# PE clock warm-up at kernel start: operands, PSUM bank and semaphores of the dummy matmuls

A Trainium2 kernel in raw Bass, reviewed for correctness before it was run.

## The reference

~~~python
import math
import jax, jax.numpy as jnp
from jax import lax
import numpy as np
D_MODEL = 1024
BATCH = 1
SEQ = 512
DEPTH = 1
HEAD_DIM = 64
NSA_HEADS = 8
NSA_KV_GROUPS = 2
NSA_GROUP_SIZE = NSA_HEADS // NSA_KV_GROUPS
CMP_BLOCK = 32
CMP_STRIDE = 16
CMP_HIDDEN = 128
SEL_BLOCK = 64
SEL_TOP_N = 16
WINDOW = 512
Q_BLOCK = 128
FORCE_BONUS = 1.0e4
ROPE_THETA = 500000.0
ROPE_DIM = HEAD_DIM // 4
SGU_GROUPS = 4
SGU_CHUNK = 128
SGU_WIDTH = 512
SGU_GROUP_DIM = SGU_WIDTH // SGU_GROUPS
FFN_HIDDEN = -(-(8 * D_MODEL) // (3 * 256)) * 256
Q_WIDTH = NSA_HEADS * HEAD_DIM
KV_WIDTH = NSA_KV_GROUPS * HEAD_DIM
NSA_GATE_WIDTH = 3 * NSA_HEADS
MERGE_GATE_WIDTH = 2 * D_MODEL
IN_PROJ_WIDTH = Q_WIDTH + 6 * KV_WIDTH + NSA_GATE_WIDTH + 2 * SGU_WIDTH + MERGE_GATE_WIDTH
DEEPNORM_ALPHA = (2.0 * DEPTH) ** 0.25
DEEPNORM_BETA = (8.0 * DEPTH) ** -0.25
LN_EPS = 1e-5
NEG_INF = -1e30
kernel_name = "nsa_gmlp_hybrid_deepnorm"
def _split_points():
    sizes = [Q_WIDTH] + [KV_WIDTH] * 6 + [NSA_GATE_WIDTH, SGU_WIDTH, SGU_WIDTH, MERGE_GATE_WIDTH]
    return [int(v) for v in np.cumsum(sizes)[:-1]]
def layer_norm(x, g, b):
    xf = x.astype(jnp.float32)
    mu = jnp.mean(xf, axis=-1, keepdims=True)
    var = jnp.mean(jnp.square(xf - mu), axis=-1, keepdims=True)
    y = (xf - mu) * lax.rsqrt(var + LN_EPS) * g.astype(jnp.float32) + b.astype(jnp.float32)
    return y.astype(x.dtype)
def partial_rope(x, positions):
    half = ROPE_DIM // 2
    freqs = ROPE_THETA ** (-jnp.arange(half, dtype=jnp.float32) / half)
    ang = positions.astype(jnp.float32)[..., None] * freqs
    cos = jnp.cos(ang)[:, :, None, :]
    sin = jnp.sin(ang)[:, :, None, :]
    xr = x[..., :ROPE_DIM].astype(jnp.float32)
    x1, x2 = xr[..., :half], xr[..., half:]
    rot = jnp.concatenate([x1 * cos - x2 * sin, x2 * cos + x1 * sin], axis=-1).astype(x.dtype)
    return jnp.concatenate([rot, x[..., ROPE_DIM:]], axis=-1)
def masked_softmax(s, mask):
    s = jnp.where(mask, s.astype(jnp.float32), NEG_INF)
    p = jax.nn.softmax(s, axis=-1)
    return jnp.where(mask, p, 0.0)
def compress(tokens, pe, w1, w2):
    B, S, G, dh = tokens.shape
    c = tokens.reshape(B, S // CMP_STRIDE, CMP_STRIDE, G, dh)
    blocks = jnp.concatenate([c[:, :-1], c[:, 1:]], axis=2)
    blocks = blocks + pe[None, None, :, None, :]
    nc = blocks.shape[1]
    flat = blocks.transpose(0, 1, 3, 2, 4).reshape(B, nc, G, CMP_BLOCK * dh)
    return jax.nn.silu(flat @ w1) @ w2
def native_sparse_attention(q, k_cmp, v_cmp, k_sel, v_sel, k_win, v_win, gates,
                            pe_ck, w_ck1, w_ck2, pe_cv, w_cv1, w_cv2):
    B, S, H, dh = q.shape
    G, R = NSA_KV_GROUPS, NSA_GROUP_SIZE
    kc = compress(k_cmp, pe_ck, w_ck1, w_ck2)
    vc = compress(v_cmp, pe_cv, w_cv1, w_cv2)
    NC = kc.shape[1]
    NS = S // SEL_BLOCK
    n_sel = min(SEL_TOP_N, NS)
    NQ = S // Q_BLOCK
    cmp_end = jnp.arange(NC) * CMP_STRIDE + CMP_BLOCK - 1
    cs = jnp.arange(NC)[:, None] * CMP_STRIDE
    ss = jnp.arange(NS)[None, :] * SEL_BLOCK
    overlap = jnp.clip(jnp.minimum(cs + CMP_BLOCK, ss + SEL_BLOCK) - jnp.maximum(cs, ss), 0, None).astype(jnp.float32) / CMP_BLOCK
    ks_blocks = k_sel.reshape(B, NS, SEL_BLOCK, G, dh).transpose(0, 3, 1, 2, 4)
    vs_blocks = v_sel.reshape(B, NS, SEL_BLOCK, G, dh).transpose(0, 3, 1, 2, 4)
    kw_pad = jnp.pad(k_win, ((0, 0), (WINDOW, 0), (0, 0), (0, 0)))
    vw_pad = jnp.pad(v_win, ((0, 0), (WINDOW, 0), (0, 0), (0, 0)))
    b_idx = jnp.arange(B)[:, None, None, None]
    g_idx = jnp.arange(G)[None, :, None, None]
    scale = HEAD_DIM ** -0.5
    sel_j = jnp.arange(NS)
    def one_block(c):
        start = c * Q_BLOCK
        t = start + jnp.arange(Q_BLOCK)
        qb = lax.dynamic_slice_in_dim(q, start, Q_BLOCK, axis=1).reshape(B, Q_BLOCK, G, R, dh) * scale
        gb = lax.dynamic_slice_in_dim(gates, start, Q_BLOCK, axis=1).reshape(B, Q_BLOCK, G, R, 3)
        s_c = jnp.einsum('bqgrd,bngd->bgrqn', qb, kc)
        p_c = masked_softmax(s_c, cmp_end[None, :] <= t[:, None])
        o_cmp = jnp.einsum('bgrqn,bngd->bqgrd', p_c.astype(vc.dtype), vc)
        imp = jnp.einsum('bgrqn,nj->bgqj', p_c, overlap)
        cur = t // SEL_BLOCK
        valid = sel_j[None, :] <= cur[:, None]
        forced = (sel_j[None, :] == 0) | (sel_j[None, :] == cur[:, None]) | (sel_j[None, :] == cur[:, None] - 1)
        score = jnp.where(valid, imp + jnp.where(forced, FORCE_BONUS, 0.0), NEG_INF)
        top_val, top_idx = lax.top_k(score, n_sel)
        top_ok = top_val > 0.5 * NEG_INF
        gk = ks_blocks[b_idx, g_idx, top_idx]
        gv = vs_blocks[b_idx, g_idx, top_idx]
        kpos = top_idx[..., None] * SEL_BLOCK + jnp.arange(SEL_BLOCK)
        m_s = top_ok[..., None] & (kpos <= t[None, None, :, None, None])
        s_s = jnp.einsum('bqgrd,bgqnkd->bgrqnk', qb, gk).reshape(B, G, R, Q_BLOCK, n_sel * SEL_BLOCK)
        p_s = masked_softmax(s_s, m_s.reshape(B, G, 1, Q_BLOCK, n_sel * SEL_BLOCK))
        o_sel = jnp.einsum('bgrqm,bgqmd->bqgrd', p_s.astype(gv.dtype), gv.reshape(B, G, Q_BLOCK, n_sel * SEL_BLOCK, dh))
        kw = lax.dynamic_slice_in_dim(kw_pad, start, WINDOW + Q_BLOCK, axis=1)
        vw = lax.dynamic_slice_in_dim(vw_pad, start, WINDOW + Q_BLOCK, axis=1)
        wpos = start - WINDOW + jnp.arange(WINDOW + Q_BLOCK)
        m_w = (wpos[None, :] <= t[:, None]) & (wpos[None, :] > t[:, None] - WINDOW) & (wpos[None, :] >= 0)
        s_w = jnp.einsum('bqgrd,bkgd->bgrqk', qb, kw)
        p_w = masked_softmax(s_w, m_w)
        o_win = jnp.einsum('bgrqk,bkgd->bqgrd', p_w.astype(vw.dtype), vw)
        out = gb[..., 0:1] * o_cmp + gb[..., 1:2] * o_sel + gb[..., 2:3] * o_win
        return out.reshape(B, Q_BLOCK, H * dh)
    outs = lax.map(one_block, jnp.arange(NQ))
    return outs.transpose(1, 0, 2, 3).reshape(B, S, H * dh)
def spatial_gating(u, v, ln_g, ln_b, w_s, b_s):
    B, S, _ = u.shape
    u = jax.nn.gelu(u)
    v = layer_norm(jax.nn.gelu(v), ln_g, ln_b)
    vc = v.reshape(B, S // SGU_CHUNK, SGU_CHUNK, SGU_GROUPS, SGU_GROUP_DIM)
    causal = jnp.tril(jnp.ones((SGU_CHUNK, SGU_CHUNK), dtype=bool))
    w = jnp.where(causal, w_s, 0.0).astype(v.dtype)
    mixed = jnp.einsum('gts,bnsgc->bntgc', w, vc) + b_s.T[None, None, :, :, None]
    return u * mixed.reshape(B, S, SGU_WIDTH)
def setup_inputs(seed: int = 0) -> dict:
    key = jax.random.key(seed)
    ks = jax.random.split(key, 24)
    L = DEPTH
    def nrm(k, shape, scale):
        return jax.random.normal(k, shape, jnp.float32) * scale
    x = nrm(ks[0], (BATCH, SEQ, D_MODEL), 1.0)
    positions = jnp.arange(SEQ, dtype=jnp.int32)[None, :] + jax.random.randint(ks[1], (BATCH, 1), 0, 1024, dtype=jnp.int32)
    return {
        'x': x,
        'positions': positions,
        'w_in': nrm(ks[2], (L, D_MODEL, IN_PROJ_WIDTH), D_MODEL ** -0.5),
        'pe_ck': nrm(ks[3], (L, CMP_BLOCK, HEAD_DIM), 0.1),
        'w_ck1': nrm(ks[4], (L, CMP_BLOCK * HEAD_DIM, CMP_HIDDEN), (CMP_BLOCK * HEAD_DIM) ** -0.5),
        'w_ck2': nrm(ks[5], (L, CMP_HIDDEN, HEAD_DIM), CMP_HIDDEN ** -0.5),
        'pe_cv': nrm(ks[6], (L, CMP_BLOCK, HEAD_DIM), 0.1),
        'w_cv1': nrm(ks[7], (L, CMP_BLOCK * HEAD_DIM, CMP_HIDDEN), (CMP_BLOCK * HEAD_DIM) ** -0.5),
        'w_cv2': nrm(ks[8], (L, CMP_HIDDEN, HEAD_DIM), CMP_HIDDEN ** -0.5),
        'ln_sgu_g': 1.0 + nrm(ks[9], (L, SGU_WIDTH), 0.1),
        'ln_sgu_b': nrm(ks[10], (L, SGU_WIDTH), 0.1),
        'w_spatial': nrm(ks[11], (L, SGU_GROUPS, SGU_CHUNK, SGU_CHUNK), SGU_CHUNK ** -0.5),
        'b_spatial': 1.0 + nrm(ks[12], (L, SGU_GROUPS, SGU_CHUNK), 0.1),
        'w_branch_nsa': nrm(ks[13], (L, Q_WIDTH, D_MODEL), DEEPNORM_BETA * Q_WIDTH ** -0.5),
        'w_branch_sgu': nrm(ks[14], (L, SGU_WIDTH, D_MODEL), DEEPNORM_BETA * SGU_WIDTH ** -0.5),
        'w_out': nrm(ks[15], (L, D_MODEL, D_MODEL), DEEPNORM_BETA * D_MODEL ** -0.5),
        'ln1_g': 1.0 + nrm(ks[16], (L, D_MODEL), 0.1),
        'ln1_b': nrm(ks[17], (L, D_MODEL), 0.1),
        'w_ffn_gate': nrm(ks[18], (L, D_MODEL, FFN_HIDDEN), DEEPNORM_BETA * D_MODEL ** -0.5),
        'w_ffn_up': nrm(ks[19], (L, D_MODEL, FFN_HIDDEN), DEEPNORM_BETA * D_MODEL ** -0.5),
        'w_ffn_down': nrm(ks[20], (L, FFN_HIDDEN, D_MODEL), DEEPNORM_BETA * FFN_HIDDEN ** -0.5),
        'ln2_g': 1.0 + nrm(ks[21], (L, D_MODEL), 0.1),
        'ln2_b': nrm(ks[22], (L, D_MODEL), 0.1),
    }
def reference(x, positions, w_in, pe_ck, w_ck1, w_ck2, pe_cv, w_cv1, w_cv2, ln_sgu_g, ln_sgu_b,
              w_spatial, b_spatial, w_branch_nsa, w_branch_sgu, w_out, ln1_g, ln1_b,
              w_ffn_gate, w_ffn_up, w_ffn_down, ln2_g, ln2_b):
    B, S, _ = x.shape
    splits = _split_points()
    h = x
    for l in range(DEPTH):
        proj = h @ w_in[l]
        q, k_c, v_c, k_s, v_s, k_w, v_w, nsa_gl, u, v, merge_gl = jnp.split(proj, splits, axis=-1)
        q = partial_rope(q.reshape(B, S, NSA_HEADS, HEAD_DIM), positions)
        kv = lambda a: a.reshape(B, S, NSA_KV_GROUPS, HEAD_DIM)
        k_c = partial_rope(kv(k_c), positions)
        k_s = partial_rope(kv(k_s), positions)
        k_w = partial_rope(kv(k_w), positions)
        nsa_gates = jax.nn.sigmoid(nsa_gl).reshape(B, S, NSA_HEADS, 3)
        o_nsa = native_sparse_attention(q, k_c, kv(v_c), k_s, kv(v_s), k_w, kv(v_w), nsa_gates,
                                        pe_ck[l], w_ck1[l], w_ck2[l], pe_cv[l], w_cv1[l], w_cv2[l])
        o_sgu = spatial_gating(u, v, ln_sgu_g[l], ln_sgu_b[l], w_spatial[l], b_spatial[l])
        g_nsa, g_sgu = jnp.split(jax.nn.sigmoid(merge_gl), 2, axis=-1)
        merged = g_nsa * (o_nsa @ w_branch_nsa[l]) + g_sgu * (o_sgu @ w_branch_sgu[l])
        mix = merged @ w_out[l]
        h = layer_norm(DEEPNORM_ALPHA * h + mix, ln1_g[l], ln1_b[l])
        ffn = (jax.nn.silu(h @ w_ffn_gate[l]) * (h @ w_ffn_up[l])) @ w_ffn_down[l]
        h = layer_norm(DEEPNORM_ALPHA * h + ffn, ln2_g[l], ln2_b[l])
    return h
_drawn_inputs = setup_inputs
def setup_inputs(seed=0):
    import zlib
    import numpy as np
    out = dict(_drawn_inputs(seed))
    spreads = {}
    factors = {'pe_ck': 8.0,
     'w_ck1': 7.271,
     'w_ck2': 7.353,
     'pe_cv': 8.0,
     'w_cv1': 3.005,
     'ln_sgu_g': 7.799,
     'ln_sgu_b': 7.562,
     'b_spatial': 5.558}
    for name, (base, spread) in spreads.items():
        noise = np.random.default_rng([zlib.crc32(name.encode()), seed]).standard_normal(out[name].shape)
        drawn = base * np.exp(spread * noise) if base else spread * noise
        out[name] = __import__('jax').numpy.asarray(drawn.astype(out[name].dtype))
    for name, factor in factors.items():
        out[name] = (out[name] * factor).astype(out[name].dtype)
    return out
~~~

## The kernel before

This version passed the check below.

Parts that the change does not touch are left out, as marked.

~~~python
def build_layer(nc, T):
    import math
    from contextlib import ExitStack
    import numpy as np
    import concourse.bass as bass
    from concourse import mybir
    fp32 = mybir.dt.float32
    f32r = mybir.dt.float32r
    i32 = mybir.dt.int32
    ALU = mybir.AluOpType
    ACT = mybir.ActivationFunctionType
    AX = mybir.AxisListType
    ds = bass.ds
    P = 128
    SEQ, D = T["x"].shape[1:]
    MT = SEQ // P
    KD = D // P
    DH = 64
    G, R = 2, 4
    PAIRS = R
    NCB = 31
    NB = 32
    STRIDE, BLOCK = 16, 32
    SG = 512
    F = T["w_ffn_gate"].shape[2]
    FT = F // P
    HALF = 8
    SCALE = DH ** -0.5
    NEG = -1e30
    ALPHA = 2.0 ** 0.25
    EPS = 1e-5
    GATE_W = 3 * G * R
    C_Q, C_KVA, C_KVB = 0, 512, 1024
    N_KVB = 2 * P + GATE_W
    C_U = C_KVB + N_KVB
    C_V = C_U + SG
    C_MERGE = C_V + SG
    U_Q, U_KVA, U_KVB, U_V, U_U = 0, 2, 4, 6, 8
    U_CK, U_MERGE0, U_CV, U_MERGE1 = 10, 11, 12, 13
    U_FILL0 = 14
    N_MERGE = 2 * D // 256
    U_BRANCH = U_FILL0 + N_MERGE - 2
    U_OUT = U_BRANCH + 4
    U_FFN = U_OUT + 4
    U_DOWN = U_FFN + FT
    U_SEVEN = U_FFN + 4
    N_SEVEN = FT - 4
    N_DOWN = FT // 2
    TILE_ORDER = (0, 1, 3, 2)
    FILL_SHARE = {0: 1.0, 1: 1.1, 2: 1.0, 3: 1.1, -1: 0.95}
    FILL_BRANCH = {0: (2.6, 2.3, 1.8), 1: (2.5, 2.2, 2.0), 2: (2.75, 1.75, 2.2), 3: (2.75, 1.75, 2.2)}
    FILL_FIRST = 2
# ... lines 53 to 66 left out
    FREQ = [float(np.float32(500000.0 ** (-j / HALF))) for j in range(HALF)]
    MAGIC = 1.5 * 2.0 ** 23
# ... lines 69 to 71 left out
    PI_IN = 3.1415925
    with ExitStack() as ctx:
        def sb(name, shape, dt, scope=ctx):
            return scope.enter_context(nc.sbuf_tensor(name, shape, dt))
        def sem(name):
            return ctx.enter_context(nc.semaphore(name))
# ... lines 78 to 83 left out
        wh = sb("wh", [P, 2, 2048], f32r)
        wl = sb("wl", [P, 2, 2048], f32r)
        xh = sb("xh", [P, KD, SEQ], f32r)
        xl = sb("xl", [P, KD, SEQ], f32r)
        ath = sb("ath", [P, 4096], f32r)
        atl = sb("atl", [P, 4096], f32r)
        ident = sb("ident", [P, P], fp32)
        first = ExitStack()
        prob = sb("prob", [P, 2, G, SEQ], fp32, first)
# ... lines 93 to 174 left out
        HEAD_AT = (0, 2, 1, 3)
# ... lines 176 to 195 left out
        sgh = att(ath, 0, 2048).rearrange("p (k s) -> p k s", k=4)
        sgl = att(atl, 0, 2048).rearrange("p (k s) -> p k s", k=4)
        hth = ath[:, :].rearrange("p (k s) -> p k s", k=KD)
        htl = atl[:, :].rearrange("p (k s) -> p k s", k=KD)
        late_h, late_l = ath[:, 0:2048], atl[:, 0:2048]
        def raw_quads(b, ks, f):
            return stage[b][:, :].rearrange("p (k n) -> p k n", k=8)[:, ks, P * f:P * f + P]
        K0, K1, K01 = slice(0, 4), slice(4, 8), slice(0, 8)
        def quads(t, q, count=1):
            flat_t = t[:, :, :].rearrange("p a b -> p (a b)")
            return flat_t[:, 512 * q:512 * (q + count)].rearrange("p (k c) -> p k c", c=P)
        def spare_quad(t):
            return t[:, 1, 1536:2048]
        def h_quad(t, ks, half):
            return t[:, ks, 256 * half:256 * half + 256]
        def t_quad(t, q):
            return t[:, 2 * q:2 * q + 2, :].rearrange("p a b -> p (a b)").rearrange("p (k c) -> p k c", c=256)
        def t_raw_quad(q):
            return t_quad(fact, 1 + q // 2) if q % 2 else t_quad(mix, q // 2)
        ah = xh[:, :, :].rearrange("p (r f) s -> p r f s", f=2)
        al = xl[:, :, :].rearrange("p (r f) s -> p r f s", f=2)
        ps = ctx.enter_context(nc.psum_tensor("ps", [P, 8, 512], fp32))
        PT0, O0, M0 = 2, 4, 6
        ST_BANKS = (PT0, PT0 + 1, M0, M0 + 1)
        def ring(t, slot):
            return t[slot][:, :] if t is stage else t[:, slot, :]
        def w4(t, slot, n=512):
            return ring(t, slot)[:, 0:4 * n].rearrange("p (k n) -> p k n", k=4)
        def w8(t, slot):
            return ring(t, slot).rearrange("p (k n) -> p k n", k=8)
        def w2d(t, slot):
            return ring(t, slot).rearrange("p (f n) -> p f n", f=2)
        def w16(t, slot):
            return ring(t, slot).rearrange("p (j h) -> p j h", j=16)
        LATE = (96, -96)
        def arrived(u):
            if u < U_FILL0:
                return u % 2, 32 * (u // 2)
            if u <= U_BRANCH:
                return 0, 32 * (U_FILL0 // 2 - 1) + 32 * (u - U_FILL0 + 1)
            return u % 2, 32 * (u // 2) + LATE[u % 2]
        def late_count(u, slot):
            return 16 * (u - slot) + LATE[slot]
        w_arrived = [sem("w_arrived0"), sem("w_arrived1")]
        w_hi, w_lo, w_used = sem("w_hi"), sem("w_lo"), sem("w_used")
        quarter_hi, quarter_lo = sem("quarter_hi"), sem("quarter_lo")
        x_arrived = [sem(f"x_arrived{k}") for k in range(KD)]
        q_arrived = [sem(f"q_arrived{k}") for k in range(KD)]
        ident_ready = sem("ident_ready")
        small_arrived = sem("small_arrived")
        xt_hi, xt_lo = sem("xt_hi"), sem("xt_lo")
        rows_done = sem("rows_done")
        raw_act, raw_dve = sem("raw_act"), sem("raw_dve")
        pool_step, dve_step = sem("pool_step"), sem("dve_step")
        masks_ready, ang_ready, trig_ready = sem("masks_ready"), sem("ang_ready"), sem("trig_ready")
        roped = sem("roped")
        tr_done = sem("tr_done")
        tok_k, tok_v = sem("tok_k"), sem("tok_v")
        op_hi, op_lo = sem("op_hi"), sem("op_lo")
        flat_ok = sem("flat_ok")
        w2_hi, w2_lo = sem("w2_hi"), sem("w2_lo")
        hid_ok, hid_tr, hid_hi, hid_lo = sem("hid_ok"), sem("hid_tr"), sem("hid_hi"), sem("hid_lo")
        kz_zero, sct_done = sem("kz_zero"), sem("sct_done")
        sct_out = [sem("sct_out0"), sem("sct_out1")]
        cmp_done, cmp_hi, cmp_lo = sem("cmp_done"), sem("cmp_hi"), sem("cmp_lo")
        sc_done, sc_max, sc_exp, pcmp_ok = sem("sc_done"), sem("sc_max"), sem("sc_exp"), sem("pcmp_ok")
        gates_ok = sem("gates_ok")
        gelu_ok, vsq_in, vsq_ok, vln_ok = sem("gelu_ok"), sem("vsq_in"), sem("vsq_ok"), sem("vln_ok")
        vh_ok, vl_ok = sem("vh_ok"), sem("vl_ok")
        wt_hi, wt_lo = sem("wt_hi"), sem("wt_lo")
        mix_done, sgu_ok = sem("mix_done"), sem("sgu_ok")
        merge_half = sem("merge_half")
        part_hi, part_lo = sem("part_hi"), sem("part_lo")
        merge_out = sem("merge_out")
        s_done, s_max, s_exp, rinv_ok = sem("s_done"), sem("s_max"), sem("s_exp"), sem("rinv_ok")
        p_ok = [sem("p_ok0"), sem("p_ok1")]
        pt_done, pt_hi, pt_lo = sem("pt_done"), sem("pt_hi"), sem("pt_lo")
        ct_done, ct_hi, ct_lo = sem("ct_done"), sem("ct_hi"), sem("ct_lo")
        pv_done, o_hi, o_lo = sem("pv_done"), sem("o_hi"), sem("o_lo")
        o_top, o_end, vz_zero, vs_ok = sem("o_top"), sem("o_end"), sem("vz_zero"), sem("vs_ok")
        st_done, st_hi, st_lo = sem("st_done"), sem("st_hi"), sem("st_lo")
        sig_ok = sem("sig_ok")
        br_done, br_prod = sem("br_done"), sem("br_prod")
        mg_ok, mg_hi, mg_lo = sem("mg_ok"), sem("mg_hi"), sem("mg_lo")
        x2_arrived, ln_arrived = sem("x2_arrived"), sem("ln_arrived")
        var_ok, sq_ok = sem("var_ok"), sem("sq_ok")
        h_ok = [sem("h_ok0"), sem("h_ok1")]
        ht_done, ht_hi, ht_lo = sem("ht_done"), sem("ht_hi"), sem("ht_lo")
        ffn_half, silu_ok, fact_ok = sem("ffn_half"), sem("silu_ok"), sem("fact_ok")
        t_raw, t_hi, t_lo = sem("t_raw"), sem("t_hi"), sem("t_lo")
        mix_s1, mix_s2, mix_s3, mix_s4 = [sem(f"mix_s{k}") for k in range(1, 5)]
        quad_hi, quad_lo = sem("quad_hi"), sem("quad_lo")
        prod_done, prod_copy, prod_read, sum_ok = sem("prod_done"), sem("prod_copy"), sem("prod_read"), sem("sum_ok")
        tile0_hi, tile0_lo, tile0_used = sem("tile0_hi"), sem("tile0_lo"), sem("tile0_used")
        a_hi, a_lo = sem("a_hi"), sem("a_lo")
        second_neg, second_in = sem("second_neg"), sem("second_in")
        rows_out = sem("rows_out")
# ... lines 293 to 297 left out
        STEPS = [(qt, g, pr, br) for qt in TILE_ORDER for g in range(G) for pr in range(2) for br in range(3)]
        N_STEPS = len(STEPS)
        SOFT_STEPS = [a for a in range(N_STEPS) if STEPS[a][3] < 2]
        SOFT = {a: s for s, a in enumerate(SOFT_STEPS)}
        PT_BANKS = [0 if br == 2 else (qt + 2) // 2 for qt, g, pr, br in STEPS]
        PAIRED = [qt < 2 and br < 2 for qt, g, pr, br in STEPS]
        S_BEFORE = [sum(br == 0 or br == 1 and not PAIRED[j] for j, (_, _, _, br) in enumerate(STEPS[:a + 1]))
# ... lines 305 to 309 left out
        PT_BEFORE = [sum(PT_BANKS[:a]) for a in range(N_STEPS + 1)]
        CMP_BANK = ps[:, O0 + 1, 2 * P:3 * P]
        CMP_AT = {(4 if a == 2 else a + 1): a for a in range(N_STEPS) if STEPS[a][2:] == (0, 2)}
        N_FILL = N_MERGE - 2
        PIECES = N_FILL * 2 * KD
        share = [FILL_SHARE[STEPS[i][0] if i < N_STEPS else -1] * FILL_BRANCH[STEPS[min(i, N_STEPS - 1)][0]][i % 3] for i in range(N_STEPS + 3)]
        FILL_AT = [FILL_FIRST + round((PIECES - FILL_FIRST) * sum(share[:i]) / sum(share)) for i in range(N_STEPS + 4)]
        def fills_done(i):
            return FILL_AT[i] // KD
        QUARTERS = [[] for _ in range(N_STEPS + 3)]
# ... lines 320 to 335 left out
        def _(sp):
# ... lines 337 to 356 left out
            for dst, src in smalls:
                sp.dma_start(dst, src, allow_slow_non_contiguous=True).then_inc(small_arrived, 16)
            for kh in range(2):
                load(U_KVA + kh, kh, rows4(w_in_d, kh, kh, C_KVA, 512))
# ... lines 361 to 414 left out
        def _(pool):
            step = Steps(pool, pool_step)
            step(pool.memset(ident[:, :], 0.0))
            pool.affine_select(out=ident[:, :], in_=ident[:, :], compare_op=ALU.not_equal, fill=1.0, base=0,
                               pattern=[[-1, P]], channel_multiplier=1).then_inc(ident_ready, 1)
            step(pool.memset(cbias[:, :, :], 0.0))
            step(pool.memset(any_block[:, :], 1.0))
# ... lines 422 to 504 left out
            for i in range(N_STEPS + 3):
# ... lines 506 to 515 left out
                if i % 12 == 2 and 14 <= i < N_STEPS:
# ... lines 517 to 519 left out
                    pool.tensor_tensor(otl[:, :, P * qt:P * qt + P], otop[:, :, :], obot[:, :, :],
                                       ALU.add).then_inc(o_lo, 1)
            def mix_first(n, b, again=True):
                pool.wait_ge(w_arrived[b], late_count(n + U_SEVEN, b))
                if again:
# ... lines 525 to 555 left out
        def _(act):
# ... lines 557 to 575 left out
            def take_rows(c, dst, n, m):
                act.wait_ge(rows_done, 3 * c + m + 1)
                act.copy(dst[:, m, :], ps[:, m, 0:n]).then_inc(raw_act, 1)
            def chunk(u, c, dst, n, n_next=2048, both=True):
                split(u + 2, 0, n_next)
                for m in (0, 2):
# ... lines 582 to 665 left out
            split(U_MERGE1, 1)
            take_merge(1, U_MERGE0, True)
            hidden(1, U_CV)
            act.wait_ge(vln_ok, MT)
# ... lines 670 to 681 left out
            split(U_FILL0 + 1, 1)
            take_merge(3, U_MERGE1, True)
            act.wait_ge(sc_max, 1)
            act.activation(pc_flat, pc_flat, ACT.Exp).then_inc(sc_exp, 1)
# ... lines 686 to 836 left out
            hi(spare_quad(wh), fact[:, 0, :]).then_inc(tile0_hi, 1)
            seven(0, 0, begin=True)
            seven(1, 1)
            with act.Fori(1, N_SEVEN // 2 - 1) as j:
# ... lines 841 to 849 left out
            act.wait_ge(prod_done, 5 * n + 2)
            hi(wh[:, 0, 0:1024], stage[0][:, 0:1024]).then_inc(quad_hi, 1)
            act.wait_ge(prod_done, 5 * n + 3)
            hi(wh[:, 0, 1024:2048], stage[0][:, 1024:2048]).then_inc(w_hi, 1)
            hi(ah[:, 0, 1, :], fact[:, 1, :]).then_inc(a_hi, 1)
            act.wait_ge(tile0_used, 1)
            late_split(U_DOWN + 1, 1)
            act.wait_ge(fact_ok, FT)
            tiles_hi(1, 1)
            with act.Fori(0, (N_DOWN - 5) // 2) as i:
                for b in range(2):
                    late_split(2 * i + U_DOWN + b + 2, b)
                    tiles_hi(2 * i + b + 2, b)
            late_split(U_DOWN + N_DOWN - 3, 0)
            tiles_hi(N_DOWN - 3, 0)
            split_to(late_h, U_DOWN + N_DOWN - 2, 1, U_DOWN)
            tiles_hi(N_DOWN - 2, 2)
            tiles_hi(N_DOWN - 1, 3)
            split_to(wh[:, 1, :], U_DOWN + N_DOWN - 1, 0, U_DOWN + N_DOWN - 3)
            for m in range(MT):
                root(MT + m)
            c = slice(768, 1024)
            act.mul(mix[:, 1, 0:256], lng[:, 1, c], mv[:, MT - 1, 0:1]).then_inc(end_shift, 1)
            act.wait_ge(end_root, 1)
            act.wait_ge(end_mid, 1)
            act.mul(mix[:, 2, 0:256], mix[:, 0, 0:256], nrm[:, MT - 1, 3:4]).then_inc(end_scaled, 1)
            act.wait_ge(end_out, 1)
            act.dma_start(out_d[:, MT - 1, c], y[:, MT - 1, c]).then_inc(stored, 16)
        @block.vector
        def _(dve):
            step = Steps(dve, dve_step)
            def split(u, slot, n=2048):
                dve.wait_ge(w_hi, u + 1)
                dve.tensor_tensor(wl[:, slot, 0:n], stage[slot][:, 0:n], wh[:, slot, 0:n].bitcast(fp32),
                                  ALU.subtract).then_inc(w_lo, 1)
            def fill_split(u):
                dve.wait_ge(w_hi, u + 1)
                dve.tensor_tensor(wl[:, u % 2, :], stage[0][:, :], wh[:, u % 2, :].bitcast(fp32),
                                  ALU.subtract).then_inc(w_lo, 1)
            def lo(dst, src, h):
                return dve.tensor_tensor(dst, src, h.bitcast(fp32), ALU.subtract)
            def q_lo(k):
                if k % 4 < 3:
                    dve.wait_ge(quarter_hi, 3 * (k // 4) + k % 4 + 1)
                else:
                    dve.wait_ge(w_hi, k // 4 + 1)
                lo(w4(wl, k // 4)[:, k % 4, :], w4(stage, k // 4)[:, k % 4, :], w4(wh, k // 4)[:, k % 4, :]).then_inc(
                    quarter_lo if k % 4 < 3 else w_lo, 1)
            for k in range(KD):
                dve.wait_ge(xt_hi, k + 1)
                lo(xl[:, k, :], x_sb[:, k, :], xh[:, k, :]).then_inc(xt_lo, 1)
                q_lo(k)
            def chunk(u, c, dst, n, n_next=2048, both=True):
                split(u + 2, 0, n_next)
                dve.wait_ge(rows_done, 3 * c + 2)
                dve.tensor_copy(dst[:, 1, :], ps[:, 1, 0:n]).then_inc(raw_dve, 1)
                dve.wait_ge(w_used, u + 2)
                dve.tensor_copy(dst[:, 3, :], ps[:, 3, 0:n]).then_inc(raw_dve, 1)
                if both:
                    split(u + 3, 1, n_next)
            chunk(U_Q, 0, q_raw, 512)
            chunk(U_KVA, 1, kva, 512, 4 * N_KVB)
            chunk(U_KVB, 2, kvb, N_KVB)
            chunk(U_V, 3, v_raw, SG, both=False)
            dve.wait_ge(tr_done, 2)
            for g in range(G):
                for par in range(2):
                    dve.tensor_copy(tok2[DH * par:DH * par + DH, 1, g, :],
                                    ps[DH * g:DH * g + DH, 5, par:SEQ:2]).then_inc(tok_v, 1)
            def operand_lo(t):
                bank = ps[:, 4 + t % 4, :]
                if t < 4:
                    dve.wait_ge(op_hi, 4 * (t - 1))
                    for shifted in range(2):
                        for g in range(G):
                            of, to = rows_of(g), rows_of(g ^ shifted)
                            lo(k_t(atl, t - 2, g)[to, :], bank[of, :], k_t(ath, t - 2, g)[of, :]).then_inc(op_lo, 1)
                else:
                    for h in range(2):
                        r, other = rows_of(h), rows_of(1 - h)
                        q = q_t((t - 4) // 2)[:, 2 * (t % 2) + h, :]
                        dve.wait_ge(op_hi, 8 + 2 * (t - 4) + h + 1)
                        dve.scalar_tensor_tensor(out=q[other, :], in0=bank[r, :], scalar=-SCALE,
                                                 in1=q[r, :].bitcast(fp32), op0=ALU.mult,
                                                 op1=ALU.subtract).then_inc(op_lo, 1)
            split(U_U + 1, 1)
            for t in range(2, 5):
                operand_lo(t)
            split(U_CK, 0)
            for t in range(5, 7):
                operand_lo(t)
            dve.wait_ge(w2_hi, 1)
            lo(w2l[:, :, :], w2[:, :, :], w2h[:, :, :]).then_inc(w2_lo, 1)
            dve.wait_ge(rows_done, 3 * 4 + 2)
            dve.tensor_copy(u_raw[:, 1, :], ps[:, 1, :]).then_inc(raw_dve, 1)
            operand_lo(7)
            dve.wait_ge(w_used, U_U + 2)
            dve.tensor_copy(u_raw[:, 3, :], ps[:, 3, :]).then_inc(raw_dve, 1)
            dve.wait_ge(part_hi, 1)
            lo(wl[:, 1, 0:1024], stage[1][:, 0:1024], wh[:, 1, 0:1024]).then_inc(part_lo, 1)
            dve.wait_ge(w_hi, U_MERGE0 + 1)
            lo(wl[:, 1, 1024:2048], stage[1][:, 1024:2048], wh[:, 1, 1024:2048]).then_inc(w_lo, 1)
            dve.wait_ge(gelu_ok, 1)
            for m in range(MT):
# ... lines 954 to 1053 left out
            def first_fill(part):
                u, cols = U_FILL0 + 1, slice(*((0, 512), (512, 1024), (1024, 2048))[part])
                dve.wait_ge(w_hi, u + 1)
                last = lo(wl[:, u % 2, cols], stage[0][:, cols], wh[:, u % 2, cols])
                if part == 2:
                    last.then_inc(w_lo, 1)
            def lo_quarter(u, quarter):
# ... lines 1061 to 1064 left out
                part = slice(512 * quarter, 512 * quarter + 512)
                last = lo(wl[:, u % 2, part], stage[0][:, part], wh[:, u % 2, part])
                if quarter == 3:
                    last.then_inc(w_lo, 1)
# ... lines 1069 to 1247 left out
            def raw_lo(n, b):
                dve.wait_ge(quad_hi, 3 * n + 1)
                lo(quads(wl, 0, 2), raw_quads(b, K01, 0), quads(wh, 0, 2)).then_inc(quad_lo, 1)
            def mix_lo(n, pair):
                dve.wait_ge(quad_hi, 3 * n + 2 + pair)
                lo(quads(wl, 2 + 2 * pair, 2), quads(mix, 2 * pair, 2), quads(wh, 2 + 2 * pair, 2)).then_inc(quad_lo, 1)
            def last_lo(n, b):
                dve.wait_ge(w_hi, n + U_SEVEN + 1)
                lo(quads(wl, 6), raw_quads(b, K1, 1), quads(wh, 6)).then_inc(w_lo, 1)
            def tile_half(n, b, f, half):
                cols = slice(256 * half, 256 * half + 256)
# ... lines 1259 to 1318 left out
            dve.wait_ge(tile0_hi, 1)
            lo(spare_quad(wl), fact[:, 0, :], spare_quad(wh)).then_inc(tile0_lo, 1)
            seven(0, 0, True)
            seven(1, 1)
            with dve.Fori(1, N_SEVEN // 2 - 1) as j:
# ... lines 1324 to 1330 left out
            def first_down(part):
# ... lines 1332 to 1335 left out
                cols = slice(1024 * part, 1024 * part + 1024)
                return lo(wl[:, 0, cols], stage[0][:, cols], wh[:, 0, cols])
            n = N_SEVEN - 1
            sum_11(n, 1)
# ... lines 1340 to 1346 left out
            lo(al[:, 0, 1, :], fact[:, 1, :], ah[:, 0, 1, :]).then_inc(a_lo, 1)
            fact_of(n, 0)
            fact_of(n, 1)
            split(U_DOWN + 1, 1)
            tiles_lo(1, 1)
            with dve.Fori(0, (N_DOWN - 5) // 2) as i:
                for b in range(2):
                    split(2 * i + U_DOWN + b + 2, b)
                    tiles_lo(2 * i + b + 2, b)
            split(U_DOWN + N_DOWN - 3, 0)
            tiles_lo(N_DOWN - 3, 0)
            split_to(late_l, late_h, U_DOWN + N_DOWN - 2, 1)
            tiles_lo(N_DOWN - 2, 2)
            tiles_lo(N_DOWN - 1, 3)
            split_to(wl[:, 1, :], wh[:, 1, :], U_DOWN + N_DOWN - 1, 0)
            def end_moments(quarter):
                return dve.bn_stats(stat_end[:, quarter, :], y[:, MT - 1, 256 * quarter:256 * quarter + 256])
            for m in range(MT):
                for half in range(2):
                    dve.wait_ge(rows_out, 2 * m + half + 1)
                    step(add_rows(m, half, 2 * m + half))
                    if m < MT - 1:
                        step(moments(m, half))
                    else:
                        step.later(end_moments(2 * half))
                        if half == 0:
                            step.later(end_moments(1))
                if m == MT - 1:
                    last = y[:, m, 768:1024]
                    dve.wait_ge(rows_out, 2 * MT + 1)
                    dve.tensor_tensor(last, last, ps[:, 0, 0:256], ALU.add).then_inc(end_sum, 1)
                    dve.wait_ge(end_sum, 1)
                    step(end_moments(3))
                variance(m, stat_end[:, :, :] if m == MT - 1 else None)
                norm(MT + m)
        @block.tensor
        def _(pe):
            def one_pass(i, out, sh, sl, mh, ml, start, stop):
                return pe.matmul(out, (sh, sh, sl)[i], (mh, ml, mh)[i], start=start and i == 0, stop=stop and i == 2)
            def mm3(*product):
                return [one_pass(i, *product) for i in range(3)][-1]
            def mm2(out, stationary, mh, ml, start, stop):
                pe.matmul(out, stationary, mh, start=start, stop=False)
                return pe.matmul(out, stationary, ml, start=False, stop=stop)
            def transpose(out, in_, k=P):
                return pe.transpose(out, in_, ident[0:k, 0:k])
            def awake(n):
                for _ in range(n):
                    transpose(ps[:, 3, 0:P], ident[:, :])
            pe.wait_ge(ident_ready, 1)
            def first_part(m, k, i):
                tok = slice(P * m, P * m + P)
                pe.matmul(ps[:, m, :], (xh, xh, xl)[i][:, k, tok], w4((wh, wl, wh)[i], 0)[:, k, :],
                          start=k == 0 and i == 0, stop=False)
            awake(13)
            for k in range(2):
                for i, ready in ((0, quarter_hi), (2, xt_lo), (1, quarter_lo)):
                    if i == 0:
                        pe.wait_ge(xt_hi, k + 1)
                    pe.wait_ge(ready, k + 1)
                    for m in range(MT):
                        first_part(m, k, i)
            for k in range(2, KD):
                pe.wait_ge(xt_lo, k + 1)
                if k % 4 < 3:
                    pe.wait_ge(quarter_lo, 3 * (k // 4) + k % 4 + 1)
                else:
                    pe.wait_ge(w_lo, k // 4 + 1)
                for m in range(MT):
                    tok = slice(P * m, P * m + P)
                    last = mm3(ps[:, m, :], xh[:, k, tok], xl[:, k, tok], w4(wh, k // 4)[:, k % 4, :],
                               w4(wl, k // 4)[:, k % 4, :], k == 0, k == KD - 1)
                    if k == KD - 1 and m < MT - 1:
                        last.then_inc(rows_done, 1)
                if k % 4 == 3:
                    last.then_inc(w_used, 1)
            def tokens(u, lh, ll, n, before, after=None):
                for kh in range(2):
                    pe.wait_ge(w_lo, u + kh + 1)
                    before(kh, None)
                    for m in range(MT):
                        before(kh, m)
                        for k in range(4):
                            kk = 4 * kh + k
                            tok = slice(P * m, P * m + P)
                            last = mm3(ps[:, m, 0:n], lh[:, kk, tok], ll[:, kk, tok], w4(wh, kh, n)[:, k, :],
                                       w4(wl, kh, n)[:, k, :], kk == 0, kk == KD - 1)
                        if kh == 1 and m < MT - 1:
                            last.then_inc(rows_done, 1)
                        if m == MT - 1:
                            last.then_inc(w_used, 1)
                        if after:
                            after(kh, m)
            def bank_free(c):
                def before(kh, m):
                    if kh == 0 and m is not None:
                        pe.wait_ge(raw_dve if m % 2 else raw_act, 2 * (c - 1) + m // 2 + 1)
                return before
            tokens(U_KVA, xh, xl, 512, bank_free(1))
            tokens(U_KVB, xh, xl, N_KVB, bank_free(2))
            tokens(U_V, xh, xl, SG, bank_free(3))
            def operand(t):
                if t == 0:
                    pe.wait_ge(roped, 1)
                elif t == 4:
                    pe.wait_ge(tok_k, 4)
                elif t == 5:
                    pe.wait_ge(tok_v, 4)
                elif t >= 6:
                    pe.wait_ge(op_lo, 4 * (t - 5))
                for m in range(MT):
                    src = (kva[:, m, P * t:P * t + P] if t < 3 else
                           kvb[:, m, 0:P] if t == 3 else q_raw[:, m, P * (t - 4):P * (t - 4) + P])
                    last = transpose(ps[:, 4 + t % 4, P * m:P * m + P], src)
                last.then_inc(tr_done, 1)
            def operands(kh, m):
                for t in ((0, 1), (2,), (3,), (4,), (5,), (6,), (7,), ())[MT * kh + m]:
                    operand(t)
            tokens(U_U, xh, xl, SG, bank_free(4), operands)
            def merge_piece(u, piece, f):
                half, k = piece // KD, piece % KD
                if piece == 0 and u == U_MERGE0:
                    pe.wait_ge(part_lo, 1)
                elif piece == (KD // 2 if u == U_MERGE0 else 0):
                    pe.wait_ge(w_lo, u + 1)
                if k == 0 and f >= 2:
                    pe.wait_ge(merge_out, f - 1)
                col = slice(P * half, P * half + P)
                last = mm3(ps[:, M0 + half, :], w8(wh, u % 2)[:, k, col], w8(wl, u % 2)[:, k, col],
                           xh[:, k, :], xl[:, k, :], k == 0, k == KD - 1)
                if k == KD - 1:
                    last.then_inc(w_used if half else merge_half, 1)
            def compress(c, u):
                pe.wait_ge(w_lo, u + 1)
                pe.wait_ge(flat_ok, c + 1)
                for j in range(16):
                    cols = slice(G * NB * j, G * NB * (j + 1))
                    last = mm3(ps[0:G * NB, 4 + c, 0:P], flath[:, c, cols], flatl[:, c, cols],
                               w16(wh, u % 2)[:, j, :], w16(wl, u % 2)[:, j, :], j == 0, j == 15)
                last.then_inc(w_used, 1)
            def hidden_transposed(c):
                pe.wait_ge(hid_ok, c + 1)
                transpose(ps[:, 2 + c, 256:256 + G * NB], hid[:, c, :], G * NB).then_inc(hid_tr, 1)
            pe.wait_ge(op_lo, 10)
            compress(0, U_CK)
            pe.wait_ge(raw_dve, 10)
            pe.wait_ge(raw_act, 10)
            pe.wait_ge(op_lo, 16)
            for piece in range(2 * KD):
                merge_piece(U_MERGE0, piece, piece // KD)
                if piece == 5:
                    hidden_transposed(0)
                if piece == 9:
# ... lines 1500 to 1502 left out
                    k2h, k2l = [t[:, :, :].rearrange("p a b -> p (a b)")[:, dup] for t in (w2h, w2l)]
                    mm3(ps[:, 2, 0:G * NB], k2h, k2l, hidh[:, :], hidl[:, :], True, True).then_inc(cmp_done, 1)
            pe.wait_ge(wt_lo, 1)
            compress(1, U_CV)
# ... lines 1507 to 1513 left out
            for piece in range(2 * KD):
# ... lines 1515 to 1523 left out
                if piece == 9:
                    pe.wait_ge(hid_lo, 2)
                    for g in range(G):
                        nh, nl = [t[:, g, :, :].rearrange("p k n -> p (k n)") for t in (hvh, hvl)]
                        last = mm3(ps[:, 3, DH * g:DH * g + DH], nh, nl, w2h[:, 2, :], w2l[:, 2, :], True, True)
                    last.then_inc(cmp_done, 1)
            pe.wait_ge(vl_ok, 1)
            pe.wait_ge(cmp_lo, G + G * PAIRS)
            pe.wait_ge(hid_ok, 2)
            for gs in range(4):
                cols = slice(P * gs, P * gs + P)
                mm3(ps[:, 2 + gs, :], wth[:, gs, :], wtl[:, gs, :], oth[:, :, cols], otl[:, :, cols],
                    True, True).then_inc(mix_done, 1)
            piece = 0
            def both_branches(t, g, n):
# ... lines 1539 to 1545 left out
            for i in range(N_STEPS + 3):
                if i in SOFT and not (PAIRED[i] and STEPS[i][3] == 1):
                    qt, g, pr, br = STEPS[i]
                    n = P * (qt + 1)
                    for hh in range(2):
# ... lines 1551 to 1555 left out
                        if PAIRED[i]:
                            last = mm2(ps[:, hh, 0:2 * n].rearrange("p (b n) -> p b n", b=2), q,
                                       both_branches(ath, g, n), both_branches(atl, g, n), True, True)
                        else:
                            last = mm2(ps[:, hh, 0:n], q, k_t(ath, br, g)[:, 0:n], k_t(atl, br, g)[:, 0:n], True, True)
                        last.then_inc(s_done, 1)
                if i >= 3:
# ... lines 1563 to 1579 left out
                    else:
                        pe.wait_ge(ct_lo, a // 6 + 1)
                        last = mm2(out, vz[:, g, pr, :, :], pch, pcl, False, True)
                    last.then_inc(pv_done, 1)
                if 2 <= i < N_STEPS + 2:
# ... lines 1585 to 1616 left out
            with pe.Fori(0, 2) as c:
                for b, (oh, ol) in enumerate(((oth, otl), (sgh, sgl))):
# ... lines 1619 to 1622 left out
                    for f in range(4):
                        if b == 0 and f >= 2:
                            pe.wait_ge(st_lo, f - 1)
                        for k in range(4):
                            col = slice(P * f, P * f + P)
                            last = mm3(ps[:, 4 * b + f, :], w4(wh, b)[:, k, col], w4(wl, b)[:, k, col], oh[:, k, :],
                                       ol[:, k, :], k == 0, k == 3)
                        if f < 3:
# ... lines 1631 to 1646 left out
            def last_rows(m, kh):
# ... lines 1648 to 1650 left out
                for k in range(4):
                    last = mm3(ps[:, m, :], xh[:, 4 * kh + k, tok], xl[:, 4 * kh + k, tok], w4(wh, kh)[:, k, :],
                               w4(wl, kh)[:, k, :], kh == 0 and k == 0, kh == 1 and k == 3)
                if m == MT - 1:
                    last.then_inc(w_used, 1)
# ... lines 1656 to 1694 left out
            for b in range(2):
                pe.wait_ge(w_lo, U_FFN + 2 + b + 1)
                for f in range(2):
                    ffn_tile(b, f, w8(wh, b), w8(wl, b)).then_inc(w_used if f else ffn_half, 1)
            def product(q, bank, mh, ml):
                for k in range(4):
                    last = mm3(ps[:, bank, 0:256], quads(wh, q)[:, k, :], quads(wl, q)[:, k, :], mh[:, k, :], ml[:, k, :],
                               k == 0, k == 3)
                return last
# ... lines 1704 to 1728 left out
            pe.wait_ge(t_lo, 4)
            seven(0, True)
            with pe.Fori(1, N_SEVEN) as n:
                seven(n)
            def last_columns(quarter, out, j, f, start, stop):
# ... lines 1734 to 1736 left out
                for i, moving in enumerate((dh, dl, dh)):
                    last = pe.matmul(out, stationary[i], moving[:, f, c], start=start and i == 0, stop=stop and i == 2,
                                     skip_group_check=True)
                return last
            def down(m, half, f, ring, dh, dl, start, stop):
# ... lines 1742 to 1745 left out
            def down_unit(j, slot):
                pe.wait_ge(w_lo, U_DOWN + 1 + j)
                pe.wait_ge(a_lo, j + 1)
                for m in range(MT):
                    for f in range(2):
                        for half in range(2):
                            last = down(m, half, f, slot, w2d(wh, slot), w2d(wl, slot), False, False)
                last.then_inc(w_used, 1)
            pe.wait_ge(quad_lo, 3 * N_SEVEN + 1)
            pe.wait_ge(tile0_lo, 1)
            for m in (2, 0, 3, 1):
# ... lines 1757 to 1763 left out
                for half in range(2):
                    c = slice(512 * half, 512 * half + 512)
                    last = mm3(ps[:, 2 * m + half, :], spare_quad(wh)[:, tok], spare_quad(wl)[:, tok],
                               w2d(wh, 0)[:, 0, c], w2d(wl, 0)[:, 0, c], True, False)
            last.then_inc(tile0_used, 1)
            pe.wait_ge(w_lo, U_DOWN + 1)
            pe.wait_ge(a_lo, 1)
            for m in range(MT):
                for half in range(2):
                    last = down(m, half, 1, 0, w2d(wh, 0), w2d(wl, 0), False, False)
            last.then_inc(w_used, 1)
            down_unit(1, 1)
            with pe.Fori(1, (N_DOWN - 3) // 2) as i:
                for b in range(2):
                    down_unit(2 * i + b, b)
            late = ((0, w2d(wh, 0), w2d(wl, 0)),
                    (2, late_h.rearrange("p (f n) -> p f n", f=2), late_l.rearrange("p (f n) -> p f n", f=2)),
                    (3, w2d(wh, 1), w2d(wl, 1)))
            for m in range(MT):
                order = ([(half, j) for half in range(2) for j in range(3)] if m else
# ... lines 1784 to 1801 left out
_INS = ["x", "positions", "w_in", "pe_ck", "w_ck1", "w_ck2", "pe_cv", "w_cv1", "w_cv2", "ln_sgu_g", "ln_sgu_b",
        "w_spatial", "b_spatial", "w_branch_nsa", "w_branch_sgu", "w_out", "ln1_g", "ln1_b", "w_ffn_gate",
        "w_ffn_up", "w_ffn_down", "ln2_g", "ln2_b"]
def kernel(**inputs):
# ... lines 1806 to 1820 left out
    for key, a in arrays.items():
        tensors[key[3:]] = nc.dram_tensor(key, a.shape, mybir.dt.from_np(a.dtype), kind="ExternalInput").ap()
    tensors["out"] = nc.dram_tensor("out", inputs["x"].shape, mybir.dt.float32, kind="ExternalOutput").ap()
# ... lines 1824 to 1827 left out
~~~

## The change

The kernel keeps TensorE busy while the first inputs arrive, so that its clock gate opens before the first projection. The warm-up now uses nine 512-column f32r matmuls on a constant that VectorE writes into a still unused quarter of slot 1 of `wl`, in place of thirteen fp32 transposes of the identity. TensorE can then start as soon as one short memset is done instead of waiting for GpSimd's identity. The identity wait moves to the first real transpose, and the dummy results go to bank 7.

~~~diff
--- before.py
+++ after.py
@@ -240,9 +240,9 @@
         w_hi, w_lo, w_used = sem("w_hi"), sem("w_lo"), sem("w_used")
         quarter_hi, quarter_lo = sem("quarter_hi"), sem("quarter_lo")
         x_arrived = [sem(f"x_arrived{k}") for k in range(KD)]
         q_arrived = [sem(f"q_arrived{k}") for k in range(KD)]
-        ident_ready = sem("ident_ready")
+        ident_ready, warm_ready = sem("ident_ready"), sem("warm_ready")
         small_arrived = sem("small_arrived")
         xt_hi, xt_lo = sem("xt_hi"), sem("xt_lo")
         rows_done = sem("rows_done")
         raw_act, raw_dve = sem("raw_act"), sem("raw_dve")
@@ -894,8 +894,9 @@
                 else:
                     dve.wait_ge(w_hi, k // 4 + 1)
                 lo(w4(wl, k // 4)[:, k % 4, :], w4(stage, k // 4)[:, k % 4, :], w4(wh, k // 4)[:, k % 4, :]).then_inc(
                     quarter_lo if k % 4 < 3 else w_lo, 1)
+            dve.memset(wl[:, 1, 0:512].bitcast(fp32), 0.7109375).then_inc(warm_ready, 1)
             for k in range(KD):
                 dve.wait_ge(xt_hi, k + 1)
                 lo(xl[:, k, :], x_sb[:, k, :], xh[:, k, :]).then_inc(xt_lo, 1)
                 q_lo(k)
@@ -1391,15 +1392,15 @@
             def transpose(out, in_, k=P):
                 return pe.transpose(out, in_, ident[0:k, 0:k])
             def awake(n):
                 for _ in range(n):
-                    transpose(ps[:, 3, 0:P], ident[:, :])
-            pe.wait_ge(ident_ready, 1)
+                    pe.matmul(ps[:, 7, :], wl[:, 1, 0:P], wl[:, 1, 0:512], start=True, stop=True)
+            pe.wait_ge(warm_ready, 1)
             def first_part(m, k, i):
                 tok = slice(P * m, P * m + P)
                 pe.matmul(ps[:, m, :], (xh, xh, xl)[i][:, k, tok], w4((wh, wl, wh)[i], 0)[:, k, :],
                           start=k == 0 and i == 0, stop=False)
-            awake(13)
+            awake(9)
             for k in range(2):
                 for i, ready in ((0, quarter_hi), (2, xt_lo), (1, quarter_lo)):
                     if i == 0:
                         pe.wait_ge(xt_hi, k + 1)
@@ -1446,8 +1447,9 @@
             tokens(U_KVB, xh, xl, N_KVB, bank_free(2))
             tokens(U_V, xh, xl, SG, bank_free(3))
             def operand(t):
                 if t == 0:
+                    pe.wait_ge(ident_ready, 1)
                     pe.wait_ge(roped, 1)
                 elif t == 4:
                     pe.wait_ge(tok_k, 4)
                 elif t == 5:
~~~

## The check

The check is the build for the chip, then a run in the instruction-level simulator with its race detector on. The run must end, and the outputs must be finite and agree with the reference within bounds. The ways it can end:

A. it passes
B. a data race: two accesses to the same memory (SBUF, PSUM or DRAM) that nothing orders, a PSUM bank conflict among them
C. a semaphore race: a wait that different increments can meet, or an increment or clear that is not ordered with a wait and can change what the wait sees
D. deadlock or hang: instructions wait on each other for ever, whether the build finds the cycle, the simulator stops, or the run times out
E. NaN or inf turns up in an output or on the way
F. wrong values: finite, but they differ from the reference by more than the check allows
G. a read of memory that was never written or still holds another tile's data, or an access out of bounds
H. the build refuses the kernel: no space, an operand or instruction that the hardware rules do not allow, or a check of the builder such as low-precision accumulation
I. the chip stops the program with an error

## The review, before the run

**Least trusted: reuse of `wl[:, 1, 0:512]`.**
- Writer 1 is VectorE: `dve.memset(wl[:, 1, 0:512].bitcast(fp32), 0.7109375).then_inc(warm_ready, 1)`.
- The reader is TensorE: nine matmuls with stationary `wl[:, 1, 0:P]` and moving `wl[:, 1, 0:512]`, after `pe.wait_ge(warm_ready, 1)`. The read after the write is ordered.
- Writer 2 is VectorE in `q_lo(k)`, which writes `w4(wl, k // 4)[:, k % 4, :]`. At k=4 that is `w4(wl, 1)[:, 0, :]`. Since `w4` cuts slot 1 into four runs of 512, this is exactly `wl[:, 1, 0:512]`.

What must hold the k=4 write back until the ninth warm-up matmul has read its operands? Before it, VectorE waits on `xt_hi >= 5` and `quarter_hi >= 3*1 + 0 + 1 = 4`. These count hi parts of x and of the weights, which follow the input arrivals. VectorE has no wait on a TensorE semaphore in this loop.

An indirect path is also missing in the code shown. The warm-up matmuls carry no `then_inc`. TensorE's first increment is `w_used` after the k=3 products, and `rows_done` comes at k=7. The hi parts for k=4 go into `xh` and slot 1 of `wh` for the first time, from `x_sb` and slot 1 of `stage`, each loaded for the first time, so their producers have no reason to wait on `w_used`. The start of this phase is partly left out, but nothing shown suggests such a wait.

Later units appear protected because the hi split that overwrites `wh` must follow `w_used`. The first fill of slot 1 never needed that protection. The warm-up now adds an earlier reader of slot 1 and no release.

In time the two may well be apart. Nine cold matmuls of 512 columns take about 9 × 427 ns = 3.8 µs, and VectorE has eight subtractions before k=4. That is timing and not ordering. The dummy result is never used, so values survive, but a race detector should report TensorE's read against VectorE's write. The cure is an increment on the last warm-up matmul and a VectorE wait before `q_lo(4)`, or a buffer that nothing refills.

The memset and the k=4 subtraction are also two VectorE writes of the same bytes, with no wait on the first. They issue in order on one engine, so this is a smaller suspicion.

**Checked and found safe.**
- Bank 7: the dummies write `ps[:, 7, :]`, 512 fp32, exactly one bank. Its next use shown is `operand(3)`, a TensorE transpose into `ps[:, 4 + t % 4, ...]`. Same engine, and nobody reads the dummy result.
- Accumulation: each dummy is `start=True, stop=True`. Bits left set in bank 7 do not matter to a fresh group. Banks 0 to 3 are no longer touched by the warm-up, and `first_part` still starts them.
- Identity: `operand(0)` gains `pe.wait_ge(ident_ready, 1)`. No earlier TensorE transpose remains, and later ones follow in TensorE's program order.
- Deadlock: the memset waits on nothing, so `warm_ready` reaches 1. One increment meets one wait of 1. One more semaphore stays below the 256 on the core, of which some are reserved.
- Uninitialised reads: the memset covers all 128 partitions and all 512 columns the dummies read.
- Numerics: 128 × 0.7109375² is about 64.7, finite and discarded.
- Shapes: a 128×128 stationary, 512 moving columns and f32r on both sides match the real matmuls.

**Smaller doubt.** The memset writes through an fp32 view while the matmul reads f32r. A builder that demands an f32r producer could refuse this. The constant is 91/128, which needs few mantissa bits, and the view looks deliberate.

Chances: A 12%, B 76%, C 1%, D 1%, E 1%, F 1%, G 1%, H 6%, I 1%.

Forecast: B.

## The result

The version failed with a data race.

~~~text
RaceCondition: Single-core race (core 0)
WRITE(wl) without proper synchronization with prior op READ(wl) which is PE instruction #9, but this WRITE is only synchronized with PE instructions through #0.
Prior Instruction I-3092 :  PE Matmult out=[dt.float32@ps_set+3584:[[4096, 128], [1, 512]]] in=[dt.float32r@wl_set+2048:[[4096, 128], [1, 512]], dt.float32r@wl_set+2048:[[4096, 128], [1, 128]]] start_tensor_calc=True stop_tensor_calc=True tile_size=(128, 128) tile_position=(0, 0) 
Current Instruction I-1568 : DVE TensorTensor wait:S[quarter_hi]>=4 out=[dt.float32r@wl_set+2048:[[4096, 128], [1, 512]]] in=[dt.float32@stage1_set:[[2048, 128], [1, 512]], dt.float32@wh_set+2048:[[4096, 128], [1, 512]]] op=AluOpType.subtract  update:S[quarter_lo]++1
~~~

## The repair

A later version passed the same check. Against the failing version:

~~~diff
--- before.py
+++ after.py
@@ -236,18 +236,19 @@
             return u % 2, 32 * (u // 2) + LATE[u % 2]
         def late_count(u, slot):
             return 16 * (u - slot) + LATE[slot]
         w_arrived = [sem("w_arrived0"), sem("w_arrived1")]
         w_hi, w_lo, w_used = sem("w_hi"), sem("w_lo"), sem("w_used")
         quarter_hi, quarter_lo = sem("quarter_hi"), sem("quarter_lo")
         x_arrived = [sem(f"x_arrived{k}") for k in range(KD)]
         q_arrived = [sem(f"q_arrived{k}") for k in range(KD)]
         ident_ready, warm_ready = sem("ident_ready"), sem("warm_ready")
+        warm_done = sem("warm_done")
         small_arrived = sem("small_arrived")
         xt_hi, xt_lo = sem("xt_hi"), sem("xt_lo")
         rows_done = sem("rows_done")
         raw_act, raw_dve = sem("raw_act"), sem("raw_dve")
         pool_step, dve_step = sem("pool_step"), sem("dve_step")
         masks_ready, ang_ready, trig_ready = sem("masks_ready"), sem("ang_ready"), sem("trig_ready")
         roped = sem("roped")
         tr_done = sem("tr_done")
         tok_k, tok_v = sem("tok_k"), sem("tok_v")
@@ -887,18 +888,20 @@
                 dve.tensor_tensor(wl[:, u % 2, :], stage[0][:, :], wh[:, u % 2, :].bitcast(fp32),
                                   ALU.subtract).then_inc(w_lo, 1)
             def lo(dst, src, h):
                 return dve.tensor_tensor(dst, src, h.bitcast(fp32), ALU.subtract)
             def q_lo(k):
                 if k % 4 < 3:
                     dve.wait_ge(quarter_hi, 3 * (k // 4) + k % 4 + 1)
                 else:
                     dve.wait_ge(w_hi, k // 4 + 1)
+                if k == 4:
+                    dve.wait_ge(warm_done, 1)
                 lo(w4(wl, k // 4)[:, k % 4, :], w4(stage, k // 4)[:, k % 4, :], w4(wh, k // 4)[:, k % 4, :]).then_inc(
                     quarter_lo if k % 4 < 3 else w_lo, 1)
             dve.memset(wl[:, 1, 0:512].bitcast(fp32), 0.7109375).then_inc(warm_ready, 1)
             for k in range(KD):
                 dve.wait_ge(xt_hi, k + 1)
                 lo(xl[:, k, :], x_sb[:, k, :], xh[:, k, :]).then_inc(xt_lo, 1)
                 q_lo(k)
             def chunk(u, c, dst, n, n_next=2048, both=True):
                 split(u + 2, 0, n_next)
@@ -1387,19 +1390,20 @@
             def mm3(*product):
                 return [one_pass(i, *product) for i in range(3)][-1]
             def mm2(out, stationary, mh, ml, start, stop):
                 pe.matmul(out, stationary, mh, start=start, stop=False)
                 return pe.matmul(out, stationary, ml, start=False, stop=stop)
             def transpose(out, in_, k=P):
                 return pe.transpose(out, in_, ident[0:k, 0:k])
             def awake(n):
                 for _ in range(n):
-                    pe.matmul(ps[:, 7, :], wl[:, 1, 0:P], wl[:, 1, 0:512], start=True, stop=True)
+                    last = pe.matmul(ps[:, 7, :], wl[:, 1, 0:P], wl[:, 1, 0:512], start=True, stop=True)
+                last.then_inc(warm_done, 1)
             pe.wait_ge(warm_ready, 1)
             def first_part(m, k, i):
                 tok = slice(P * m, P * m + P)
                 pe.matmul(ps[:, m, :], (xh, xh, xl)[i][:, k, tok], w4((wh, wl, wh)[i], 0)[:, k, :],
                           start=k == 0 and i == 0, stop=False)
             awake(9)
             for k in range(2):
                 for i, ready in ((0, quarter_hi), (2, xt_lo), (1, quarter_lo)):
                     if i == 0:
~~~

## Which parts matter

Each of these was run through the same check:

- only the part of the repair at lines 245 to 245 (from `small_arrived = sem("small_arrived")`) of the failing version: failed with a data race, as before
- the repair without its part at lines 896 to 896 (from `lo(w4(wl, k // 4)[:, k % 4, :], w4(stage, k // 4)[:, k % 4, :], w4(wh,`) of the failing version: failed with a data race, as before
- the repair without its part at lines 1396 to 1396 (from `pe.matmul(ps[:, 7, :], wl[:, 1, 0:P], wl[:, 1, 0:512], start=True, sto`) of the failing version: deadlocked ("DeadlockException: Deadlock detected! / simulate(): machine quiescent with 44 timeline(s) still parked — deadlock: /   core 0 I-1569: parked on SemWait { wait: SyncWait { sync_type: semaphore, id: 125, ant_name: Some("warm_done"), wait_mode: sem_ge_imm, wait_value: Some(1), wait_reg: None }, receive_overhead_ns: 7 }")

## Why

**The fault.** The change gives `wl[:, 1, 0:512]` a new early reader. `dve.memset(wl[:, 1, 0:512].bitcast(fp32), 0.7109375).then_inc(warm_ready, 1)` fills it. `awake(9)` then issues nine matmuls that take both operands from it: `pe.matmul(ps[:, 7, :], wl[:, 1, 0:P], wl[:, 1, 0:512], start=True, stop=True)`. The same 512 columns are the real destination of `q_lo(4)`. There `w4(wl, k // 4)[:, k % 4, :]` is slot 1, run 0.

`warm_ready` orders the memset before the matmuls. Nothing orders the matmuls before the refill. Up to `q_lo(4)`, VectorE waits only on `xt_hi`, `quarter_hi` and, in `q_lo(3)`, `w_hi`. The matmuls increment no semaphore.

**How the message arises.**
- The current instruction waits for `S[quarter_hi]>=4`, which is `3 * (k // 4) + k % 4 + 1` at k = 4. It writes `wl_set+2048`, and 2048 is where slot 1 of `[P, 2, 2048]` begins. It reads `stage1_set` and `wh_set+2048`, and it updates `quarter_lo`. That is `q_lo(4)`.
- The prior instruction is a TensorE matmul into `ps_set+3584`. Since 7 × 512 = 3584, that is bank 7. Its two inputs, 512 and 128 columns wide, both start at `wl_set+2048`, so it is one of the warm-up matmuls.
- "this WRITE is only synchronized with PE instructions through #0" says that the checker found no order between this write and the matmul it prints, PE instruction #9. This also rules out an indirect order through the lines left out.

**The repair.** Three parts work together: the semaphore `warm_done`, `last.then_inc(warm_done, 1)` on the last warm-up matmul, and `dve.wait_ge(warm_done, 1)` at `k == 4` before the subtraction. The runs of parts show how they divide the work:
- The semaphore declaration alone leaves the race.
- The repair without the VectorE wait also leaves the race, so the increment alone orders nothing.
- The repair without the increment deadlocks. VectorE is parked on `warm_done` at 1, and nothing raises it. This is a missing increment and not a cycle. In code order, VectorE at `q_lo(4)` comes first. TensorE's k = 4 trip needs `quarter_lo` at 4, which that subtraction would have raised. Only one of the 44 parked timelines is printed.

**Why it is a cure.** The wait makes the refill follow the last reader's completion. One increment covers all nine matmuls, because the Trainium skill's TensorE page says that matmuls complete in program order. The wait can be met: `awake(9)` comes before every TensorE wait on the hi and lo parts, and it needs only the memset, which VectorE issues before its loop. The memset is now also ordered before the refill by way of the matmuls.

**What has nothing to do with it.** Bank 7, the constant, the count of nine and the `ident_ready` wait moved to `operand(0)` all stand unchanged in the passing version. The f32r operands written through an fp32 view were accepted.

**What the evidence does not settle.** The message does not fix how "#9" is counted, although nine warm-up matmuls suggest the last. It is also open whether the memset and the refill, two VectorE writes with no VectorE wait on the memset between them in the failing version, would have been reported by themselves. Using a buffer that is never refilled would be another cure (not run).

## On a chip

Probably no wrong output: an early refill would only change operands of matmuls whose result in bank 7 is discarded, and VectorE's write does not depend on them. This rests on the code shown, where bank 7 is next overwritten by a TensorE transpose in `operand(3)`; nothing was run on a chip. The order itself is truly missing, since the Trainium skill's architecture page says that engines run independently and only semaphores order them.

## The review in hindsight

The review was right in letter and place. The deciding step was to expand `w4(wl, k // 4)[:, k % 4, :]` at k = 4 and find exactly the 512 columns that the warm-up reads. It then named the waits of the k = 4 trip, `xt_hi` at 5 and `quarter_hi` at 4, and found no wait in the loop on a semaphore that TensorE raises. It did not list the wait on `w_hi` at 1 in `q_lo(3)`, which changes nothing here. The tool names the same instruction by `S[quarter_hi]>=4`. The review also set timing apart from ordering instead of letting the 3.8 µs estimate close the question, and its first cure is the repair that passed.

One count needs care. "VectorE has eight subtractions before k=4" holds up to the start of the k = 4 trip; the `xl` subtraction of that trip also comes before `q_lo(4)`, so nine precede the write. This did not bear on the verdict.

Its smaller doubt, that the builder might refuse the fp32 view of an f32r operand, did not come true, because the simulator reached the race.

## What to carry to other kernels

When a change borrows a still unused part of a buffer for a warm-up or other dummy work, find the first real write to those bytes and the wait that holds it until the last dummy read. A semaphore from producer to reader says nothing about reader to next writer, and a first fill often has no release wait because it never had an earlier reader. That the dummy result is thrown away does not stop the race detector from objecting. Add the increment and the wait together: here the increment without the wait still raced, and the wait without the increment deadlocked.
